# A change to a kernel

A Trainium2 kernel in raw Bass. Each change is traced through the code before it is run; then its result is given, and at the end why.

## The inputs

From the reference program:

~~~python
D_MODEL = 2048
BATCH = 1
SEQ = 512
DEPTH = 1
DEC_BATCH = 8
DEC_SEQ = 4
PAST_LEN = 2048
PAGE_SIZE = 128
MIX_WIDTH = D_MODEL
NSA_HEAD_DIM = 64
NSA_HEADS = (3 * MIX_WIDTH // 4) // NSA_HEAD_DIM
NSA_KV_HEADS = 4
NSA_GROUP = NSA_HEADS // NSA_KV_HEADS
CMP_STRIDE = 16
CMP_LEN = 2 * CMP_STRIDE
SEL_LEN = 64
SEL_TOP_N = 16
NSA_WINDOW = 512
DIL_HEAD_DIM = 128
DIL_CONFIGS = ((128, 1), (512, 4), (2048, 16))
DIL_GROUPS = len(DIL_CONFIGS)
DIL_HEADS = (MIX_WIDTH // 4) // DIL_HEAD_DIM
N_ATT_HEADS = NSA_HEADS + DIL_GROUPS * DIL_HEADS
NUM_BUCKETS = 32
MAX_DISTANCE = 128
N_EXPERT_GROUPS = 4
EXPERTS_PER_GROUP = 4
N_EXPERTS = N_EXPERT_GROUPS * EXPERTS_PER_GROUP
TOP_K_EXPERT = 2
D_EXPERT = D_MODEL // 8
Q_BLOCK = 128
ALPHA = (2 * DEPTH) ** 0.25
BETA = (8 * DEPTH) ** -0.25
IN_Q_NSA = NSA_HEADS * NSA_HEAD_DIM
IN_KV_NSA = 6 * NSA_KV_HEADS * NSA_HEAD_DIM
IN_GATE = NSA_HEADS * 3
IN_DIL = DIL_GROUPS * DIL_HEADS * DIL_HEAD_DIM
NEG = -1e30
TINY = 1e-30
~~~

The reference program's inputs, by name, type and shape:

~~~text
x_prompt: float32 [1, 512, 2048]
x_sample: float32 [8, 4, 2048]
cache_nsa: float32 [1, 160, 128, 4, 4, 64]
cache_nsa_win: float32 [1, 8, 512, 2, 4, 64]
cache_dil0: float32 [1, 8, 128, 2, 4, 128]
cache_dil1: float32 [1, 8, 512, 2, 4, 128]
cache_dil2: float32 [1, 8, 2048, 2, 4, 128]
page_table: int32 [8, 16]
c_prompt: float32 [1, 2048]
c_sample: float32 [8, 2048]
rel_bias: float32 [32, 36]
w_ada: float32 [1, 2048, 12288]
b_ada: float32 [1, 12288]
w_in: float32 [1, 2048, 7752]
cmp_pool: float32 [1, 2, 32, 4]
w_o: float32 [1, 2048, 2048]
ln_g: float32 [1, 2, 2048]
ln_b: float32 [1, 2, 2048]
w_router_group: float32 [1, 2048, 4]
b_router_group: float32 [1, 4]
w_router_expert: float32 [1, 2048, 16]
b_router_expert: float32 [1, 16]
w_gate_up: float32 [1, 16, 2048, 512]
w_down: float32 [1, 16, 256, 2048]
~~~

## The kernel

This version passes the check below. Parts that the changes do not touch are left out, as marked.

~~~python
import math
from contextlib import ExitStack
import numpy as np
import concourse.bass as bass
from concourse import mybir
F32 = mybir.dt.float32
U32 = mybir.dt.uint32
I32 = mybir.dt.int32
ALU = mybir.AluOpType
ACT = mybir.ActivationFunctionType
AX = mybir.AxisListType
P = 128
D = 2048
KT = D // P
SEQ = 512
DB, DS = 8, 4
NS = DB * DS
TOK = SEQ + NS
TT = [(t * P, min(P, TOK - t * P)) for t in range((TOK + P - 1) // P)]
NTT = len(TT)
PAST = 2048
PAGE = 128
N_PAGES = PAST // PAGE
HD, NH, KV, G = 64, 24, 4, 6
DHD, DH, NG = 128, 4, 3
# ... lines 26 to 32 left out
C_DV = C_DK + NG * DH * DHD
COLS = C_DV + NG * DH * DHD
BLK = 512
NBLK = (COLS + BLK - 1) // BLK
LASTW = COLS - (NBLK - 1) * BLK
NE, DE = 16, 256
# ... lines 39 to 45 stand in the diff
NEG = -1e30
TINY = 1e-30
FORCED = 1e4
EPS = 1e-5
R_NSA = 1023
# ... lines 51 to 66 left out
def shape_tables():
# ... lines 68 to 117 left out
    tabs["real"] = (row < TOK).astype(np.float32)
    pair = np.stack([row, TOK + row], 1) + 1.0
    tabs["pair_no"] = np.where(row[:, None, :] < TOK, pair, 0.0).reshape(P, 2 * NTT).astype(np.float32)
    steps = np.concatenate([i(P), i(NE), HOME + GR * i(14)])
    tabs["steps"] = np.broadcast_to(steps, (P, P + NE + 14)).astype(np.float32).copy()
    tabs["first"] = np.broadcast_to(np.arange(16, 0, -1), (P, 16)).astype(np.float32).copy()
    return tabs
class Prog:
    def __init__(self, nc, ins, outs):
        self.nc, self.i, self.o = nc, ins, outs
        self.ctx = ExitStack()
        self.phase = None
        self.ring = self.sb("ring", [P, 4, 8, BLK])
        self.xt = self.sb("xt", [P, KT, TOK])
        self.ident = self.sb("ident_sb", [P, P])
        self.dilT = self.sb("dilT", [P, DH, NS])
# ... lines 134 to 139 stand in the diff
        self.tab_out = self.sem("tab_out")
        self.last_in = self.sem("last_in")
        self.pairs_in = [self.sem(f"pairs_in{t}") for t in range(4)]
        self.router_in = self.sem("router_in")
        self.mods_out = self.sem("mods_out")
        self.banks = [self.ctx.enter_context(nc.psum_tensor(f"bank{i}", [P, 512], F32)) for i in range(8)]
        self.proj = nc.dram_tensor("proj", [TOK, COLS], F32).ap()
        self.modd = nc.dram_tensor("modd", [9, 4 * D], F32).ap()
        self.mods = nc.dram_tensor("mods", [NS, 4 * D], F32).ap()
        self.od = nc.dram_tensor("od", [NG, SEQ, DH, 130], F32).ap()
        self.x1d = nc.dram_tensor("x1d", [TOK, D], F32).ap()
        self.hd = nc.dram_tensor("hd", [TOK, D], F32).ap()
        self.pairs = nc.dram_tensor("pairs", [2 * TOK, D], F32).ap()
# ... lines 153 to 155 left out
    def sb(self, name, shape, dt=F32, ctx=None):
        return (ctx or self.ctx).enter_context(self.nc.sbuf_tensor(name, shape, dt))
    def sem(self, name, ctx=None):
        sem = self.nc.alloc_semaphore(name)
        if ctx is not None:
            if self.phase is not ctx:
                self.phase, own = ctx, []
                self.own = own
                ctx.callback(self.nc.all_engine_barrier)
                ctx.callback(lambda: self.nc.clear_and_free_semaphores(own))
            self.own.append(sem)
        return sem
    def load_half(self, eng, slot, w, row0, col0, width=BLK, wait=None):
        if wait is not None:
            eng.wait_ge(self.ring_used, wait)
        src = w[row0:row0 + 8 * P, bass.ds(col0, width)].rearrange("(t p) c -> p t c", p=P)
        eng.dma_start(self.ring[:, slot, :, 0:width], src).then_inc(self.ring_full[slot], 16)
def load_ada(R, eng, w_ada, b, kp, slot, wait):
    if wait is not None:
        eng.wait_ge(R.ring_used, wait)
    src = w_ada[2 * kp * P:2 * (kp + 1) * P, bass.ds(b * D, D)].rearrange("(t p) c -> p t c", p=P)
    eng.dma_start(R.ring[:, slot, :, :].rearrange("p (t k) c -> p t (k c)", t=2), src).then_inc(R.ring_full[slot], 16)
def ada_product(pe, R, ct, bank, kp, slot):
    for t in range(2):
        for j in range(4):
            last = pe.matmul(bank[32 * j:32 * j + 32, :], ct[:, 2 * kp + t, :], R.ring[:, slot, 4 * t + j, :],
                             start=(kp == 0 and t == 0), stop=(kp == 7 and t == 1))
    last.then_inc(R.ring_used, 1)
def phase_ada(R, M, w_ada, w_in, rown, rowd, tblq, work):
    nc, I = R.nc, R.i
    NB = ADA_FIRST
    CB = 2 * KT // 4
    mod, ct = M["mod"], M["ct"]
    with ExitStack() as ctx:
# ... lines 190 to 207 left out
        mod_done = R.sem("mod_done", ctx)
# ... lines 209 to 211 left out
        block = ctx.enter_context(nc.Block())
        ps_mod, ps_x, ps_b = R.banks[0:2], R.banks[2:4], R.banks[4:6]
        NC = (B_COLS + 511) // 512
        bw = [min(512, B_COLS - 512 * c) for c in range(NC)]
        @block.sync
# ... lines 217 to 226 stand in the diff
                eng.dma_start(ohs[:, c % 2, :, 0:bw[c]], I["oh_smp"].rearrange("p (q c) -> p q c", q=DS)[:, :, 512 * c:512 * c + bw[c]]).then_inc(oh_in[c % 2], 16)
            spread_bias_rows(R, rown, rowd, eng)
            eng.dma_start(cs[0:1, :], I["c_prompt"]).then_inc(c_in, 16)
            eng.dma_start(cs[1:9, :], I["c_sample"]).then_inc(c_in, 16)
            eng.dma_start(R.ident[:, :], I["ident"]).then_inc(id_in, 16)
            for t, (t0, n) in enumerate(TT):
                if t >= 2:
                    eng.wait_ge(xT_ps, 4 * (t - 1))
                src = I["x_prompt"][0, t0:t0 + n, :] if t < 4 else I["x_sample"].rearrange("b q d -> (b q) d")
# ... lines 236 to 245 left out
            for j in range(4):
                src = I["b_ada"].rearrange("a (b j c) -> a j b c", b=6, j=4)[:, j]
                eng.dma_start(mod[32 * j:32 * j + 9, :, :], src.to_broadcast([9, 6, BLK])).then_inc(b_in, 16)
            eng.wait_ge(R.tab_out, 32)
        @block.scalar
        def _(act):
            act.wait_ge(c_in, 32)
            act.activation(cs[:, :], cs[:, :], ACT.Silu).then_inc(silu_done, 1)
            for t, (t0, n) in enumerate(TT):
                for j in range(4):
                    u = 4 * t + j
                    act.wait_ge(xT_ps, u + 1)
                    act.activation(R.xt[:, 4 * j:4 * j + 4, t0:t0 + n],
                                   ps_x[u % 2][:, 0:4 * n].rearrange("p (k n) -> p k n", n=n), ACT.Copy).then_inc(xT_done, 1)
        @block.tensor
        def _(pe):
# ... lines 262 to 267 left out
            def x_transposes(t, j):
                t0, n = TT[t]
# ... lines 270 to 284 left out
            for n in range(8 * NB):
                if 3 <= n < 3 + 2 * NC and n % 2:
                    sample_bias((n - 3) // 2)
                pe.wait_ge(R.ring_full[n % 4], 16 * (n // 4) + 16)
# ... lines 289 to 293 left out
            pe.wait_ge(mod_done, NB)
# ... lines 295 to 299 left out
        def _(dve):
            def modulation(b):
                dve.wait_ge(R.ring_used, 8 * b + 8)
                dve.tensor_tensor(mod[:, b, :], ps_mod[b][:, :], mod[:, b, :], ALU.add).then_inc(mod_done, 1)
            dve.memset(ct[:, :, :], 0.0).then_inc(ct_zero, 1)
            dve.memset(mod[:, :, :], 0.0).then_inc(ct_zero, 1)
            dve.wait_ge(ct_ps, 1)
            dve.wait_ge(ct_zero, 2)
            dve.tensor_copy(ct[:, :, 0:9], ps_mod[0][:, 0:9 * KT].rearrange("p (k n) -> p k n", n=9)).then_inc(ct_ready, 1)
# ... lines 309 to 314 left out
            for b in range(1, NB):
                modulation(b)
# ... lines 317 to 319 left out
            def cols_of(b):
                return modt[:, b * KT:(b + 1) * KT, :].rearrange("p (j c) r -> p j c r", j=4)
# ... lines 322 to 325 left out
            for k in range(KT):
                dve.tensor_scalar(R.xt[:, k, 0:SEQ], R.xt[:, k, 0:SEQ], modt[:, KT + k, 0:1], modt[:, k, 0:1],
                                  ALU.mult, ALU.add)
            for w in range(2):
                dve.tensor_copy(sc_s[:, w, :, :].rearrange("p k (b q) -> p k b q", q=DS),
                                modt[:, w * KT:(w + 1) * KT, 1:9].unsqueeze(3).to_broadcast([P, KT, DB, DS])).then_inc(sc_done, 1)
            xs = R.xt[:, :, SEQ:TOK]
            dve.wait_ge(sc_done, 2)
# ... lines 334 to 451 stand in the diff
def phase_bias_rows(R, rown, rowd, tblq, w_ada, work):
    nc, I = R.nc, R.i
    with ExitStack() as ctx:
        rowid = R.sb("rowid_sb", [P, 1], ctx=ctx)
# ... lines 456 to 532 left out
def phase_nsa_prompt(R, W, w_o):
    nc, I = R.nc, R.i
# ... lines 535 to 539 left out
    with ExitStack() as ctx:
        ring = R.ring[:, :, :, :].rearrange("p a b c -> p (a b c)")
# ... lines 542 to 583 left out
        def _(eng):
# ... lines 585 to 590 left out
            eng.dma_start(gn.rearrange("p (t c) -> p t c", t=4), R.proj[0:SEQ, C_GATE:C_GATE + 72].rearrange("(t p) c -> p t c", p=P)).then_inc(s["gate_in"], 16)
            for p in range(NPAIR):
                if p >= 2:
                    eng.wait_ge(s["psB" if p > 2 else "c_ps"], 6 * (p - 3) + 1 if p > 2 else 1)
                eng.dma_start(qn[p % 2], R.proj[0:SEQ, p * P:(p + 1) * P].rearrange("(t p) c -> p t c", p=P)).then_inc(s[f"q_in{p % 2}"], 16)
# ... lines 596 to 606 left out
        def _(pe):
# ... lines 608 to 637 left out
            def scores(n):
# ... lines 639 to 647 left out
                for k in ((0, 1) if kind is None else (kind,)):
                    c0 = 0 if kind is not None else P * (i + 1) * k
# ... lines 650 to 703 left out
            def values(p, x):
                kv = p // 3
                if x == 0:
                    pe.wait_ge(s["eA"], evA(6 * p + 6))
                    pe.wait_ge(s["eB"], evB(6 * p + 6))
                    if p >= 2:
                        pe.wait_ge(s["o_done"], p - 1)
                    for h in range(2):
                        at = slice(32 * h, 32 * h + 31)
                        pe.matmul(ps_o[p % 2][64 * h:64 * h + 64, :], vc[at, kv, :], ecT[p % 2][at, :], start=True, stop=False, skip_group_check=True)
                    return
                for k, kt in (((0, 2), (1, 2)), ((0, 1), (0, 3)), ((1, 1), (1, 3)), ((0, 0),), ((1, 0),))[x - 1]:
                    for h in range(2):
                        last = pe.matmul(ps_o[p % 2][64 * h:64 * h + 64, kt * P:SEQ], vn[:, k, kt, kv * HD:kv * HD + HD],
                                         eT[p % 2][:, h, k, 4 * kt:10 + kt:3, :], start=False, stop=(x == 5), skip_group_check=True)
                if x == 5:
                    last.then_inc(s["pv"], 1)
# ... lines 721 to 734 left out
        def _(dve):
# ... lines 736 to 752 left out
            def add_bias(n):
                p, t = n // 6, n % 6
                i, kind = ROW[t]
                w, c0 = P * (i + 1), 384 - P * i
# ... lines 757 to 895 left out
def copy_old_rows(R, eng, b):
    I, O = R.i, R.o
    eng.dma_start(flat_rows(O[5], b, 0, 508, 16), flat_rows(I["cache_nsa_win"], b, 4, 512, 16)).then_inc(R.copied, 16)
    for g, (win, a) in enumerate(((128, 16), (512, 32), (2048, 128))):
        eng.dma_start(flat_rows(O[7 + 2 * g], b, 0, win - 4, a), flat_rows(I[f"cache_dil{g}"], b, 4, win, a)).then_inc(R.copied, 16)
def copy_late(R, eng, part):
    I, O = R.i, R.o
    last = DB - 1
# ... lines 904 to 915 left out
        for kv, c0 in enumerate((C_DK, C_DV)):
# ... lines 917 to 941 left out
    nc, I = R.nc, R.i
# ... lines 943 to 1102 left out
def merge_weights(dve, m, lse, w, tot, ready, wait_act, chain):
# ... lines 1104 to 1112 left out
    for g in range(NG):
        ins = dve.tensor_tensor(w[:, g], lse[:, g], tot, ALU.subtract)
# ... lines 1115 to 1119 left out
    for g in range(NG):
        ins = dve.tensor_tensor(w[:, g], w[:, g], tot, ALU.mult)
    link(ins)
    return step[0]
def phase_dil_merge(R):
    nc = R.nc
    with ExitStack() as ctx:
# ... lines 1127 to 1155 left out
        def _(dve):
            n = merge_weights(dve, oc[:, :, :, 128], lse[:, :, :], w[:, :, :], tot[:, :], s["dve"],
                              lambda k: dve.wait_ge(s["act"], k), s["chain"])
            for g in range(NG):
                ins = dve.tensor_tensor(oc[:, g, :, 0:DHD], oc[:, g, :, 0:DHD], w[:, g, :].unsqueeze(2).to_broadcast([P, 16, DHD]), ALU.mult)
# ... lines 1161 to 1168 left out
S_SEL, S_SNEW, S_WIN, S_WNEW, S_CMP = 0, PAST, PAST + NS, PAST + NS + 512, PAST + 2 * NS + 512
# ... lines 1170 to 1173 left out
    eng.indirect_dma_start(out=pages[:, g, :], out_offset=None, in_=R.i["cache_nsa"].rearrange("l n t a h d -> (l n t) (a h d)"),
                           in_offset=bass.IndirectOffsetOnAxis(ap=at, axis=0)).then_inc(done[g // 4], 16)
def gather_even_pages(R, eng, pages, g0, g1):
    for g in range(g0, g1):
        gather_page(R, eng, pages, g, R.idx_all[:, g:g + 1], R.even_pages)
def phase_nsa_sample(R, even_pages):
    nc, I = R.nc, R.i
    with ExitStack() as ctx:
        ring = R.ring[:, :, :, :].rearrange("p a b c -> p (a b c)")
        xt = R.xt[:, :, :].rearrange("p a b -> p (a b)")
# ... lines 1184 to 1218 left out
        CK = ("sel0", "cmp", "sel1", "sel2", "sel3", "win")
        CR = 64
        done = lambda n: n + 1 + CR
        b0, kt_b, s_b, sm, pt_b = B[0], B[1:3], B[3:5], B[5], B[6:8]
        width = lambda k: P - 1 if CK[k] == "cmp" else 512
        PT = [("cmp", S_CMP, P - 1), ("win", S_WIN, 512), ("winn", S_WNEW, NS)] + \
             [(f"sel{c}", 512 * c, 512) for c in range(4)] + [("seln", S_SNEW, NS)]
        with nc.Block() as block:
# ... lines 1227 to 1244 left out
            def _(eng):
                for pr in range(2):
                    for par in range(2):
                        c0 = (2 * pr + par) * G * HD
# ... lines 1249 to 1265 left out
            def _(pe):
# ... lines 1267 to 1320 left out
                def transpose_p(it, bb, x):
                    r = 8 * (2 * it + bb) + x
                    name, c0, n = PT[x]
# ... lines 1324 to 1333 left out
                def values(it, bb, x, first, end):
                    r = 8 * (2 * it + bb) + x
                    name, c0, n = PT[x]
                    if name not in ("winn", "seln"):
                        pe.wait_ge(s["pt_ready"], done(r + 1 if name in ("win", "sel3") else r))
                    for t in range((n + P - 1) // P):
                        w = min(P, n - t * P)
                        for kv in range(KV):
                            if name == "cmp":
                                v = kcn[0:P - 1, 256 + 64 * kv:320 + 64 * kv]
                            elif name == "win":
                                v = win[bb][:, t, 256 + 64 * kv:320 + 64 * kv]
                            elif name == "winn" or name == "seln":
                                v = skv[:, 5 if name == "winn" else 3, 64 * kv:64 * kv + 64]
                            else:
                                v = pages[bb][:, 4 * int(name[3]) + t, 768 + 64 * kv:832 + 64 * kv]
                            last = pe.matmul(sm[32 * kv:32 * kv + 32, 256:320], pts[x % 2][0:w, t * P + 32 * kv:t * P + 32 * kv + 32], v,
                                             start=(first and t == 0), stop=(end and (t + 1) * P >= n))
                    return last
# ... lines 1353 to 1590 left out
def phase_dil_sample(R):
    nc, I = R.nc, R.i
# ... lines 1593 to 1596 left out
    with ExitStack() as ctx:
        xt = R.xt[:, :, :].rearrange("p a b -> p (a b)")
# ... lines 1599 to 1616 left out
        st = {n: R.sb("d_" + n, [P, NG], ctx=ctx) for n in ("m", "nm", "den", "lse", "w", "rd")}
# ... lines 1618 to 1748 left out
        def _(dve):
# ... lines 1750 to 1803 left out
            for g in range(NG):
                ins = dve.tensor_scalar(e[:, g, :], e[:, g, :], st["w"][:, g:g + 1], None, ALU.mult)
# ... lines 1806 to 1816 left out
def wo_quarters(pe, R, slot, nb, half):
    for k in range(8):
        for j in range(4):
            last = pe.matmul(R.banks[7][32 * j:32 * j + 32, nb * P:(nb + 1) * P], R.xt[:, 8 * half + k, SEQ:TOK],
                             R.ring[:, slot, k, P * j:P * j + P], start=(half == 0 and k == 0), stop=(half == 1 and k == 7),
                             skip_group_check=True)
# ... lines 1823 to 1825 left out
def phase_wo_norm(R, W, w_o, first, next_loads):
    nc, I = R.nc, R.i
    NB = D // BLK
    HALF = D // 2
    xs_rows = I["x_sample"].rearrange("b q d -> (b q) d")
    with ExitStack() as ctx:
# ... lines 1832 to 1886 left out
        def _(pe):
            def product(u, t, nb, free):
                sl = 2 * (nb % 2)
                if u >= 5:
                    pe.wait_ge(s["evac"], u - 4)
                for k in range(KT):
                    mm = pe.matmul(u_bank[u % 5][:, :], R.xt[:, k, t * P:(t + 1) * P], R.ring[:, sl + k // 8, k % 8, :],
                                   start=(k == 0), stop=(k == KT - 1))
                    if free and k % 8 == 7:
                        mm.then_inc(R.ring_used, 1)
                return mm
# ... lines 1898 to 1907 left out
            def logits(t, ready, count):
                t0, n = TT[t]
# ... lines 1910 to 1912 left out
                for k in range(KT):
                    last = pe.matmul(R.banks[7][0:n, 20 * t:20 * t + 20], R.xt[:, k, t0:t0 + n], W["wr"][:, k, :], start=(k == 0), stop=(k == KT - 1),
                                     skip_group_check=True)
                return last
            for u in range(2 * NB):
# ... lines 1918 to 1922 left out
                if t == 1:
                    for half in range(2):
                        mm = wo_quarters(pe, R, 2 * (nb % 2) + half, nb, half)
                        mm.then_inc(R.ring_used, 1)
            for u in range(2 * NB, 4 * NB):
# ... lines 1928 to 1933 left out
                mm = product(u, t, nb, t == 3)
# ... lines 1935 to 1959 left out
        def _(dve):
            dve.memset(eps[:, :], EPS).then_inc(s["eps"], 1)
            def evac(u, t, nb):
# ... lines 1963 to 2118 left out
def pair_views(R):
    ring = R.ring[:, :, :, :].rearrange("p a b c -> p (a b c)")
# ... lines 2121 to 2139 left out
        for n, src in (("lng", "ln_g"), ("lnb", "ln_b")):
            eng.dma_start(four("f" + n)[q], R.i[src][0, 1:2, :].rearrange("t (n j c) -> j t n c", j=4, c=P)[j].to_broadcast([NS, D // BLK, P])).then_inc(R.last_in, 16)
def phase_last_norm(R, W, outs):
    nc, I = R.nc, R.i
    NB = D // BLK
# ... lines 2145 to 2278 left out
def phase_router(R, W):
    nc, I = R.nc, R.i
    BIG = 1e30
    NP = 2 * NTT
    with ExitStack() as ctx:
        lg = R.sb("lg", [P, NTT, 20], ctx=ctx)
        br, first, before, real, pair_no, steps = (W[n] for n in ("br", "first", "before", "real", "pair_no", "steps"))
# ... lines 2286 to 2294 left out
        extra, home = (R.sb(f"rt_e{i}", [P, 16], ctx=ctx) for i in range(2))
# ... lines 2296 to 2301 left out
        prod = R.sb("rt_prod", [P, 2, NTT, 16], ctx=ctx)
# ... lines 2303 to 2469 left out
def phase_experts(R, W, w_gu, w_dn, first):
# ... lines 2471 to 2474 left out
    with ExitStack() as ctx:
# ... lines 2476 to 2486 left out
        def slot(n, c):
# ... lines 2488 to 2500 left out
        def _(eng):
            eng.wait_ge(R.mods_out, 16)
            for j in range(NE):
                for half in range(2 if j >= 2 else 0):
                    eng.wait_ge(R.ring_used, gu_done(j - 2) - 1 + half)
                    sl = 2 * (j % 2) + half
                    eng.dma_start(R.ring[:, sl, :, :], w_gu[j].rearrange("(p t) c -> p t c", p=P)[:, 8 * half:8 * half + 8, :]).then_inc(R.ring_full[sl], 16)
# ... lines 2508 to 2510 left out
            eng.wait_ge(R.ring_used, gu_done(NE - 1))
# ... lines 2512 to 2514 left out
            for t, f in enumerate(pair_views(R)):
                for i in range(2):
                    eng.dma_start(f[i], R.pairs[i * TOK + t * P:i * TOK + (t + 1) * P, :]).then_inc(R.pairs_in[t], 16)
        @block.gpsimd
        def _(eng):
            def gather(j):
                if j >= 2:
                    eng.wait_ge(s["hsT_ps"], 4 * (j - 2) + 4)
                eng.indirect_dma_start(out=hs[j % 2][:, :], out_offset=None, in_=R.hd,
                                       in_offset=bass.IndirectOffsetOnAxis(ap=own[:, 0, j:j + 1], axis=0),
                                       bounds_check=TOK - 1, oob_is_err=False).then_inc(s[f"hs_in{j % 2}"], 16)
            def scatter(j):
                eng.wait_ge(s["y_done"], 4 * j + 4)
                eng.indirect_dma_start(out=R.pairs, out_offset=bass.IndirectOffsetOnAxis(ap=own[:, 1, j:j + 1], axis=0),
                                       in_=y[j % 2][:, :], in_offset=None,
                                       bounds_check=2 * TOK - 1, oob_is_err=False).then_inc(s[f"y_out{j % 2}"], 16)
# ... lines 2531 to 2538 left out
            def near(j):
                for q in range(2):
                    if j:
                        eng.wait_ge(R.ring_used, gu_done(j - 1) - 1 + q)
# ... lines 2543 to 2546 left out
            def far(n):
                x, r = n // 3, n % 3
                if n < 2:
                    eng.wait_ge(R.ring_used, gu_done(NE - 1))
# ... lines 2551 to 2587 left out
        def _(pe):
# ... lines 2589 to 2600 left out
            def gate_up(j, half):
# ... lines 2602 to 2605 left out
                if j < NE:
                    pe.wait_ge(R.ring_full[2 * (j % 2) + half], 16 * (first + j // 2) + 16)
# ... lines 2608 to 2611 left out
                    last.then_inc(R.ring_used, 1)
# ... lines 2613 to 2662 left out
        def _(act):
            for j in range(NGT):
# ... lines 2665 to 2671 left out
                act.activation(hidT[j % 2][:, :, :].rearrange("p f r -> p (f r)"), x_bank[:, 0:2 * P], ACT.Copy).then_inc(s["hidT_done"], 1)
                if j >= 2:
                    act.wait_ge(s[f"y_out{j % 2}"], 16 * (j // 2))
                for c in range(4):
                    act.wait_ge(s["dn"], 4 * j + c + 1)
                    act.activation(y[j % 2][:, c * BLK:(c + 1) * BLK], d_bank[c][:, :], ACT.Copy).then_inc(s["y_done"], 1)
        @block.vector
        def _(dve):
            def evac(j, g):
# ... lines 2681 to 2684 left out
            for g in range(4):
                evac(0, g)
            for j in range(NGT):
                if j + 1 < NGT:
                    evac(j + 1, 0)
                    evac(j + 1, 1)
                dve.wait_ge(s["silu"], j + 1)
                if j >= 2:
                    dve.wait_ge(s["hidT_ps"], j - 1)
                dve.tensor_tensor(hid[j % 2][:, :], sg[j % 2][:, :], gu_bank[:, DE:2 * DE], ALU.mult).then_inc(s["hid"], 1)
                if j + 1 < NGT:
                    evac(j + 1, 2)
                    evac(j + 1, 3)
def build(nc, ins, outs):
# ... lines 2699 to 2705 stand in the diff
            eng.wait_ge(R.ring_used, wait + s)
            src = w_gu[s // 2].rearrange("(p t) c -> p t c", p=P)[:, 8 * (s % 2):8 * (s % 2) + 8, :]
            eng.dma_start(R.ring[:, s, :, :], src).then_inc(R.ring_full[s], 16)
    with R.ctx:
        with ExitStack() as c2:
# ... lines 2711 to 2714 left out
            even_pages = R.sb("even_pages", [P, N_PAGES, 1024], ctx=c1)
            with ExitStack() as c:
                M = {"mod": R.sb("mod", [P, 6, BLK], ctx=c), "ct": R.sb("ct", [P, KT, 32], ctx=c)}
                with ExitStack() as c0:
                    rown = R.sb("rown", [NH, R_NSA], ctx=c0)
                    rowd = R.sb("rowd", [DH, NG, R_DIL], ctx=c0)
                    tblq = R.sb("tblq", [NBKT + 1, DS, P], ctx=c0)
# ... lines 2722 to 2733 stand in the diff
            phase_dil_prompt(R)
            phase_dil_merge(R)
            W = {"tab_view": lambda h: hankel(R.rown, h, W_NSA)}
            phase_nsa_prompt(R, W, w_o)
        with ExitStack() as c:
            W = {"gw": R.sb("gw", [P, 2, NTT], ctx=c), "own": R.sb("own", [P, 2, NGT], U32, ctx=c), "gidx": R.sb("gidx", [P, 2, NGR], U32, ctx=c),
                 "didx": R.sb("didx", [P, NGR], U32, ctx=c)}
            with ExitStack() as c3:
                W.update({n: R.sb("rt_" + n, shape, ctx=c3) for n, shape in (("wr", [P, KT, 20]), ("br", [P, 20]), ("first", [P, 16]), ("before", [P, P]),
                                                                              ("real", [P, NTT]), ("pair_no", [P, 2 * NTT]), ("steps", [P, P + NE + 14]))})
                phase_wo_norm(R, W, w_o, wo_at, load_gu)
                phase_router(R, W)
            W["wd"] = R.sb("wd", [P, 2, 2, D], ctx=c)
            W["gwd"] = R.sb("gwd", [P, 2, D], ctx=c)
            W["n2_lng"] = R.sb("n2_lng", [P, D], ctx=c)
# ... lines 2749 to 2754 left out
def kernel(**inputs):
# ... lines 2756 to 2760 left out
    arrays, ins = {}, {}
    for name, a in {**inputs, **shape_tables()}.items():
        a = _np.ascontiguousarray(a)
        arrays[f"in_{name}"] = a
        ins[name] = nc.dram_tensor(f"in_{name}", a.shape, _mybir.dt.from_np(a.dtype), kind="ExternalInput").ap()
# ... lines 2766 to 2769 left out
~~~

## The check

Each version is built for the chip and then run in the instruction-level simulator with its race detector on. The run must end, and the outputs must be finite and agree with the reference within bounds. A version can fail by a data race, a semaphore race, a deadlock, NaN or inf, wrong values, a read of memory that it has not written, or a refusal by the build. The simulator fills memory that was never written with NaN and refuses most reads of bytes that still belong to an earlier tile. The race detector takes semaphore waits and drains, with what follows from them, as order. Queue order serves between TensorE's matmuls and transposes, except in the row-tile case below; on another engine it does not order a compute instruction's write after an earlier compute instruction's read, whatever the distance. It also counts as data races, when nothing orders them, two engines on one PSUM bank and 32-partition quadrant, reads included; two matmuls from different row tiles of one tiling mode into one bank and quadrant; and two Pool instructions in which different Q7 cores both read or both write the same 16 partitions, the cores being counted from each operand's start partition. A wait on an engine's compute instruction covers its earlier compute instructions. Most reads of SBUF or PSUM bytes last written under another tensor's name are refused, padding included.

## Change 1, to the kernel above

~~~diff
--- before.py
+++ after.py
@@ -39,7 +39,7 @@
 HOME, GR = 96, 32
 NGR = 28
 NFAR = (NGR - NE) // 4
-PAGES_FIRST = 13
+PAGES_FIRST = 10
 ADA_FIRST = 2
 NGT = NE + NFAR
 ALPHA = 2 ** 0.25
@@ -134,6 +134,10 @@
         self.nsaT = self.xt[:, 12, 0:12 * NS].rearrange("p (k t) -> p k t", k=12)
         self.ring_full = [self.sem(f"ring_full{s}") for s in range(4)]
         self.ring_used = self.sem("ring_used")
+        self.upper_in = self.sem("upper_in")
+        self.lower_in = [self.sem(f"lower_in{i}") for i in range(2)]
+        self.narrow_in = self.sem("narrow_in")
+        self.ada_in = [self.sem(f"ada_in{i}") for i in range(2)]
         self.even_pages = [self.sem(f"even_pages{c}") for c in range(4)]
         self.copied = self.sem("copied")
         self.copied_late = self.sem("copied_late")
@@ -217,10 +221,15 @@
         def _(eng):
             for n in range(4, 8 * NB):
                 load_ada(R, eng, w_ada, n // 8, n % 8, n % 4, n - 3)
-            for s in range(2):
-                R.load_half(eng, s, w_in, s * 8 * P, 0, wait=8 * NB - 3 + s)
-            for s in range(2, 4):
-                load_ada(R, eng, w_ada, NB, s - 2, s, 8 * NB - 3 + s)
+            eng.wait_ge(R.ring_used, 8 * NB - 3)
+            load_narrow(R, eng, w_in)
+            eng.wait_ge(R.ring_used, 8 * NB - 2)
+            for p in range(2):
+                load_ada_rows(R, eng, w_ada, p)
+            eng.wait_ge(R.ring_used, 8 * NB - 1)
+            load_upper(R, eng, w_in, 1)
+            eng.wait_ge(R.ring_used, 8 * NB)
+            load_lower(R, eng, w_in, 1)
         @block.gpsimd
         def _(eng):
             def one_hots(c):
@@ -334,118 +343,274 @@
             dve.tensor_tensor(xs, xs, sc_s[:, 1, :, :], ALU.mult).then_inc(sc_done, 1)
             dve.wait_ge(sc_done, 3)
             dve.tensor_tensor(xs, xs, sc_s[:, 0, :, :], ALU.add)
-def sample_quarters(pe, R, lhs, k0, slot, width, start, stop):
-    q = width // 4
-    for k in range(8):
-        for j in range(4):
-            last = pe.matmul(R.banks[NTT - 1][32 * j:32 * j + 32, 0:q], lhs[:, k0 + k, SEQ:TOK], R.ring[:, slot, k, q * j:q * j + q],
-                             start=(start and k == 0), stop=(stop and k == 7))
-    return last
-def store_quarters(eng, out, stage, nb, width, stored):
+UPPER, LOWER, ADA = 2, (0, 3), 1
+def narrow_view(R):
+    return R.ring[:, LOWER[0], :, :].rearrange("p k c -> p (k c)")[:, 0:KT * LASTW].rearrange("p (k c) -> p k c", c=LASTW)
+def load_narrow(R, eng, w_in):
+    src = w_in[:, (NBLK - 1) * BLK:COLS].rearrange("(t p) c -> p t c", p=P)
+    eng.dma_start(narrow_view(R), src).then_inc(R.narrow_in, 16)
+def load_upper(R, eng, w_in, it):
+    src = w_in[0:D // 2, (it - 1) * BLK:it * BLK].rearrange("(t p) c -> p t c", p=P)
+    eng.dma_start(R.ring[:, UPPER, :, :], src).then_inc(R.upper_in, 16)
+def load_lower(R, eng, w_in, it):
+    src = w_in[D // 2:D, (it - 1) * BLK:it * BLK].rearrange("(t p) c -> p t c", p=P)
+    eng.dma_start(R.ring[:, LOWER[it % 2], :, :], src).then_inc(R.lower_in[it % 2], 16)
+def load_ada_rows(R, eng, w_ada, p):
+    b, kc = ADA_FIRST + p // KT, p % KT
+    eng.dma_start(R.ring[:, ADA, 4 * (p % 2):4 * (p % 2) + 4, :].rearrange("p k c -> p (k c)"),
+                  w_ada[kc * P:(kc + 1) * P, b * D:(b + 1) * D]).then_inc(R.ada_in[p % 2], 16)
+def store_quarters(eng, out, stage, col0, width, stored):
     q = width // 4
     for j in range(4):
-        eng.dma_start(out[SEQ:TOK, bass.ds(nb * BLK + q * j, q)], stage[32 * j:32 * j + 32, 0:q]).then_inc(stored, 16)
-def phase_proj(R, M, w_ada, w_in, first, beside, even_pages):
+        eng.dma_start(out[SEQ:TOK, col0 + q * j:col0 + q * j + q], stage[32 * j:32 * j + 32, 0:q]).then_inc(stored, 16)
+def phase_proj(R, M, w_ada, w_in, beside, even_pages):
     nc = R.nc
-    NB = 6 - ADA_FIRST
+    NPC = (6 - ADA_FIRST) * KT
+    HB = BLK // 2
     mod, ct = M["mod"], M["ct"]
+    pieces = {0: []}
+    for it in range(1, NBLK):
+        p0 = sum(len(x) for x in pieces.values())
+        pieces[it] = list(range(p0, p0 + (5 if it <= NPC - 4 * (NBLK - 1) else 4)))
     with ExitStack() as ctx:
-        stage = [even_pages[:, PAGES_FIRST:N_PAGES, :].rearrange("p g c -> p (g c)")[:, 0:NTT * BLK].rearrange("p (t c) -> p t c", c=BLK),
-                 R.sb("proj_stage", [P, NTT, BLK], ctx=ctx)]
-        done = R.sem("proj_done", ctx)
-        evac = R.sem("proj_evac", ctx)
-        mod_done = R.sem("proj_mod_done", ctx)
+        ep = even_pages[:, :, :].rearrange("p g c -> p (g c)")
+        T1, T2, T3, T4 = (ep[:, 2048 * a:2048 * a + 2048].rearrange("p (k c) -> p k c", c=HB) for a in (0, 1, 2, 5))
+        S1, S2, S4 = (ep[:, 2048 * a:2048 * a + 2048].rearrange("p (k q n) -> p k q n", k=8, q=2) for a in (3, 4, 6))
+        xq = R.xt[:, :, 0:SEQ].rearrange("p k (q i n) -> p k q i n", q=2, i=2)
+        A11, A12, A21, A22 = xq[:, 0:8, :, 0, :], xq[:, 8:16, :, 0, :], xq[:, 0:8, :, 1, :], xq[:, 8:16, :, 1, :]
+        S3 = A21
+        extra = R.sb("proj_stage", [P, 2048 + 2 * P], ctx=ctx)
+        stage = [ep[:, 14336:16384].rearrange("p (t c) -> p t c", c=BLK), extra[:, 0:2048].rearrange("p (t c) -> p t c", c=BLK)]
+        smp = [extra[:, 2048 + P * a:2048 + P * a + P] for a in range(2)]
+        prod = R.sem("pj_prod", ctx)
+        ada_used = R.sem("pj_ada_used", ctx)
+        copied = R.sem("pj_copied", ctx)
+        summed = R.sem("pj_summed", ctx)
+        s_made = R.sem("pj_s_made", ctx)
+        mod_done = R.sem("pj_mod_done", ctx)
         modd_out = R.sem("modd_out", ctx)
-        stored = [R.sem(f"proj_out{i}", ctx) for i in range(2 * NTT)]
-        stage_free = R.sem("proj_stage_free", ctx)
+        stored = [[R.sem(f"pj_out{a}{t}", ctx) for t in range(NTT)] for a in range(2)]
+        stage_free = R.sem("pj_stage_free", ctx)
         block = ctx.enter_context(nc.Block())
-        mod_bank = R.banks[5:7]
-        def rounds(eng, body):
-            with eng.Fori(0, NB - 1) as b:
-                for r in range(4):
-                    body(b, r, BLK)
-            for r in range(4):
-                body(NB - 1, r, BLK if r < 3 else LASTW)
+        bank = [[R.banks[3 * q + i] for i in range(3)] for q in range(2)]
+        smp_bank, mod_bank = R.banks[6], R.banks[7]
+        upper = R.ring[:, UPPER, :, :]
+        B11, B12 = upper[:, :, 0:HB], upper[:, :, HB:BLK]
+        def lower(it, c):
+            return R.ring[:, LOWER[it % 2], :, HB * c:HB * c + HB]
+        def prod_at(it, i):
+            return 15 * it + i
+        def summed_at(it, i):
+            return 10 * it + i
+        def copied_at(it, i):
+            return 9 * it + i
         @block.sync
         def _(eng):
-            def load(b, r, width):
-                it = 4 * b + r
-                used = 4 * (first + it) - 3
-                for s in range(2):
-                    R.load_half(eng, s, w_in, s * 8 * P, it * BLK, width, wait=used + s)
-                for s in range(2, 4):
-                    load_ada(R, eng, w_ada, b + ADA_FIRST, 2 * r + s - 2, s, used + s)
-            for r in range(1, 4):
-                load(0, r, BLK)
-            with eng.Fori(1, NB - 1) as b:
-                for r in range(4):
-                    load(b, r, BLK)
-            for r in range(4):
-                load(NB - 1, r, BLK if r < 3 else LASTW)
+            def load_ada_next(c):
+                if c + 2 < NPC:
+                    eng.wait_ge(ada_used, c + 1)
+                    load_ada_rows(R, eng, w_ada, c + 2)
+            for it in range(1, NBLK):
+                more = it + 1 < NBLK
+                if more:
+                    eng.wait_ge(prod, prod_at(it - 1, 13))
+                    if it >= 2:
+                        eng.wait_ge(summed, summed_at(it - 2, 10))
+                    load_lower(R, eng, w_in, it + 1)
+                load_ada_next(pieces[it][0])
+                if more:
+                    eng.wait_ge(prod, prod_at(it, 5))
+                    eng.wait_ge(summed, summed_at(it - 1, 7))
+                    load_upper(R, eng, w_in, it + 1)
+                for c in pieces[it][1:]:
+                    load_ada_next(c)
         @block.tensor
         def _(pe):
-            def body(b, r, width):
-                it = 4 * b + r
-                for s in range(2):
-                    pe.wait_ge(R.ring_full[s], 16 * (first + it) + 16)
-                    for t, (t0, n) in enumerate(TT):
-                        if s == 0:
-                            pe.wait_ge(evac, NTT * it + t + 1)
-                        if t == NTT - 1:
-                            mm = sample_quarters(pe, R, R.xt, 8 * s, s, width, s == 0, s == 1)
-                            break
-                        for k in range(8):
-                            mm = pe.matmul(R.banks[t][0:n, 0:width], R.xt[:, 8 * s + k, t0:t0 + n], R.ring[:, s, k, 0:width],
-                                           start=(s == 0 and k == 0), stop=(s == 1 and k == 7))
-                        if s == 1:
-                            mm.then_inc(done, 1)
-                    mm.then_inc(R.ring_used, 1)
-                if r == 0:
-                    pe.wait_ge(mod_done, b + 1)
-                for s in range(2, 4):
-                    pe.wait_ge(R.ring_full[s], 16 * (first + it) + 16)
-                    ada_product(pe, R, ct, mod_bank[0], 2 * r + s - 2, s)
-            pe.sem_inc(evac, NTT)
-            pe.sem_inc(mod_done, 1)
-            rounds(pe, body)
+            def ada(c):
+                kc = c % KT
+                if kc == 0 and c > 0:
+                    pe.wait_ge(mod_done, c // KT)
+                pe.wait_ge(R.ada_in[c % 2], 16 * (c // 2) + 16)
+                for j in range(4):
+                    last = pe.matmul(mod_bank[32 * j:32 * j + 32, :], ct[:, kc, :], R.ring[:, ADA, 4 * (c % 2) + j, :], start=(kc == 0), stop=(kc == KT - 1))
+                last.then_inc(ada_used, 1)
+            def product(q, i, a, b, start):
+                for k in range(8):
+                    last = pe.matmul(bank[q][i][:, 0:HB], a[:, k, q, :], b[:, k, :], start=(start and k == 0), stop=(k == 7), skip_group_check=True)
+                last.then_inc(prod, 1)
+            pe.wait_ge(R.narrow_in, 16)
+            w = narrow_view(R)
+            for t in range(4):
+                for k in range(KT):
+                    last = pe.matmul(R.banks[t][:, 0:LASTW], R.xt[:, k, t * P:(t + 1) * P], w[:, k, :], start=(k == 0), stop=(k == KT - 1))
+                last.then_inc(prod, 1)
+            n = LASTW // 4
+            for k in range(KT):
+                for j in range(4):
+                    last = pe.matmul(smp_bank[32 * j:32 * j + 32, 0:n], R.xt[:, k, SEQ:TOK], w[:, k, n * j:n * j + n], start=(k == 0), stop=(k == KT - 1))
+            last.then_inc(prod, 11)
+            for it in range(1, NBLK):
+                beside_ada = list(pieces[it])
+                pe.wait_ge(R.upper_in, 16 * it)
+                for q in range(2):
+                    pe.wait_ge(copied, copied_at(it - 1, 8 + q))
+                    product(q, 0, A11, B11, True)
+                ada(beside_ada.pop(0))
+                pe.wait_ge(R.lower_in[it % 2], 16 * ((it + 1) // 2))
+                for q in range(2):
+                    pe.wait_ge(summed, summed_at(it - 1, 1 + q))
+                    product(q, 1, A12, lower(it, 0), True)
+                for k in range(KT):
+                    w = upper if k < 8 else R.ring[:, LOWER[it % 2], :, :]
+                    for j in range(4):
+                        last = pe.matmul(smp_bank[32 * j:32 * j + 32, 0:P], R.xt[:, k, SEQ:TOK], w[:, k % 8, P * j:P * j + P], start=(k == 0), stop=(k == KT - 1))
+                last.then_inc(prod, 1)
+                ada(beside_ada.pop(0))
+                if it == 1:
+                    pe.wait_ge(s_made, 4)
+                pe.wait_ge(summed, summed_at(it - 1, 3))
+                for q in range(2):
+                    pe.wait_ge(summed, summed_at(it - 1, 8 + q))
+                    product(q, 2, S1, T1, True)
+                pe.wait_ge(summed, summed_at(it - 1, 6))
+                for q in range(2):
+                    pe.wait_ge(copied, copied_at(it, 1 + q))
+                    product(q, 0, S2, T2, False)
+                ada(beside_ada.pop(0))
+                pe.wait_ge(summed, summed_at(it - 1, 7))
+                for q in range(2):
+                    pe.wait_ge(copied, copied_at(it, 6 + q))
+                    product(q, 0, S3, T3, False)
+                if len(beside_ada) == 2:
+                    ada(beside_ada.pop(0))
+                for q in range(2):
+                    pe.wait_ge(copied, copied_at(it, 4 + q))
+                    product(q, 2, S4, lower(it, 1), False)
+                ada(beside_ada.pop(0))
+                pe.wait_ge(summed, summed_at(it - 1, 10))
+                for q in range(2):
+                    pe.wait_ge(summed, summed_at(it, 4 + q))
+                    product(q, 0, A22, T4, False)
         @block.scalar
         def _(act):
-            def body(b, r, width):
-                it = 4 * b + r
+            act.wait_ge(stage_free, 1)
+            for t in range(4):
+                act.wait_ge(prod, t + 1)
+                act.activation(stage[0][:, t, 0:LASTW], R.banks[t][:, 0:LASTW], ACT.Copy).then_inc(copied, 1)
+            act.wait_ge(prod, prod_at(0, 15))
+            act.activation(smp[0][:, 0:LASTW // 4], smp_bank[:, 0:LASTW // 4], ACT.Copy).then_inc(copied, 5)
+            for it in range(1, NBLK):
+                st = stage[it % 2]
                 act.wait_ge(stage_free, it + 1)
-                for t, (t0, n) in enumerate(TT):
-                    w_ = width
-                    if t < NTT - 1:
-                        act.wait_ge(done, (NTT - 1) * it + t + 1)
-                    else:
-                        act.wait_ge(R.ring_used, 4 * (first + it) + 2)
-                        n, w_ = P, width // 4
-                    act.activation(stage[r % 2][0:n, t, 0:w_], R.banks[t][0:n, 0:w_], ACT.Copy).then_inc(evac, 1)
-            rounds(act, body)
+                for q in range(2):
+                    act.wait_ge(prod, prod_at(it, 1 + q))
+                    act.activation(st[:, 2 * q, 0:HB], bank[q][0][:, 0:HB], ACT.Copy).then_inc(copied, 1)
+                act.wait_ge(prod, prod_at(it, 5))
+                act.activation(smp[it % 2][:, :], smp_bank[:, 0:P], ACT.Copy).then_inc(copied, 1)
+                for q in range(2):
+                    act.wait_ge(prod, prod_at(it, 6 + q))
+                    act.activation(st[:, 2 * q + 1, HB:BLK], bank[q][2][:, 0:HB], ACT.Copy).then_inc(copied, 1)
+                for q in range(2):
+                    act.wait_ge(prod, prod_at(it, 8 + q))
+                    act.activation(st[:, 2 * q, HB:BLK], bank[q][0][:, 0:HB], ACT.Copy).then_inc(copied, 1)
+                for q in range(2):
+                    act.wait_ge(prod, prod_at(it, 14 + q))
+                    act.activation(st[:, 2 * q + 1, 0:HB], bank[q][0][:, 0:HB], ACT.Copy).then_inc(copied, 1)
         @block.vector
         def _(dve):
-            with dve.Fori(0, NB) as b:
-                dve.wait_ge(R.ring_used, 4 * first + 16 * b + 16)
-                cols = mod[:, bass.ds(b + ADA_FIRST, 1), :].rearrange("p a c -> p (a c)")
-                dve.tensor_tensor(cols, mod_bank[0][:, :], cols, ALU.add).then_inc(mod_done, 1)
+            def modulation(b):
+                dve.wait_ge(ada_used, KT * b + KT)
+                cols = mod[:, b + ADA_FIRST, :]
+                dve.tensor_tensor(cols, mod_bank[:, :], cols, ALU.add).then_inc(mod_done, 1)
+            def make_T1(it, n):
+                dve.wait_ge(R.upper_in, 16 * it)
+                dve.tensor_tensor(T1, B12, B11, ALU.subtract).then_inc(summed, n)
+            def make_T2(it, n):
+                dve.wait_ge(R.lower_in[it % 2], 16 * ((it + 1) // 2))
+                dve.wait_ge(summed, summed_at(it - 1, 3))
+                dve.tensor_tensor(T2, lower(it, 1), T1, ALU.subtract).then_inc(summed, n)
+            def make_T3(it, n):
+                dve.tensor_tensor(T3, lower(it, 1), B12, ALU.subtract).then_inc(summed, n)
+            def make_T4(it, n):
+                dve.wait_ge(summed, summed_at(it - 1, 6))
+                dve.tensor_tensor(T4, lower(it, 0), T2, ALU.subtract).then_inc(summed, n)
+            dve.tensor_tensor(S1, A21, A22, ALU.add).then_inc(s_made, 1)
+            make_T1(1, 3)
+            dve.wait_ge(s_made, 1)
+            dve.tensor_tensor(S2, S1, A11, ALU.subtract).then_inc(s_made, 1)
+            make_T2(1, 3)
+            make_T3(1, 1)
+            dve.wait_ge(s_made, 2)
+            dve.tensor_tensor(S4, A12, S2, ALU.subtract).then_inc(s_made, 1)
+            make_T4(1, 3)
+            dve.wait_ge(prod, 4)
+            dve.tensor_tensor(S3, A11, A21, ALU.subtract).then_inc(s_made, 1)
+            for it in range(1, NBLK):
+                st = stage[it % 2]
+                more = it + 1 < NBLK
+                if pieces[it][0] % KT == 0 and pieces[it][0] > 0:
+                    modulation(pieces[it][0] // KT - 1)
+                for q in range(2):
+                    dve.wait_ge(prod, prod_at(it, 3 + q))
+                    dve.wait_ge(copied, copied_at(it, 1 + q))
+                    dve.tensor_tensor(st[:, 2 * q, 0:HB], st[:, 2 * q, 0:HB], bank[q][1][:, 0:HB], ALU.add).then_inc(summed, 1)
+                if pieces[it][1] % KT == 0:
+                    modulation(pieces[it][1] // KT - 1)
+                dve.wait_ge(prod, prod_at(it, 7))
+                if more:
+                    make_T1(it + 1, 1)
+                else:
+                    dve.sem_inc(summed, 1)
+                for q in range(2):
+                    dve.wait_ge(prod, prod_at(it, 10 + q))
+                    dve.wait_ge(copied, copied_at(it, 4 + q))
+                    c22 = st[:, 2 * q + 1, HB:BLK]
+                    dve.tensor_tensor(c22, c22, bank[q][0][:, 0:HB], ALU.add).then_inc(summed, 1)
+                if more:
+                    make_T2(it + 1, 1)
+                    make_T3(it + 1, 1)
+                else:
+                    dve.sem_inc(summed, 2)
+                for q in range(2):
+                    dve.wait_ge(prod, prod_at(it, 12 + q))
+                    dve.wait_ge(copied, copied_at(it, 6 + q))
+                    c12 = st[:, 2 * q, HB:BLK]
+                    dve.tensor_tensor(c12, c12, bank[q][2][:, 0:HB], ALU.add).then_inc(summed, 1)
+                if more:
+                    dve.wait_ge(prod, prod_at(it, 15))
+                    make_T4(it + 1, 1)
+            modulation(NPC // KT - 1)
         @block.gpsimd
         def _(eng):
-            def body(b, r, width):
-                it = 4 * b + r
-                for t, (t0, n) in enumerate(TT):
-                    eng.wait_ge(evac, NTT * it + t + 1 + NTT)
-                    out = stored[(r % 2) * NTT + t]
-                    if t == NTT - 1:
-                        store_quarters(eng, R.proj, stage[r % 2][:, t, :], it, width, out)
-                        break
-                    eng.dma_start(R.proj[t0:t0 + n, bass.ds(it * BLK, width)], stage[r % 2][0:n, t, 0:width]).then_inc(out, 16)
+            def all_stored(it):
                 for t in range(NTT):
-                    eng.wait_ge(stored[(r % 2) * NTT + t], (32 * b + 16 * (r // 2) + 16) * (4 if t == NTT - 1 else 1))
+                    eng.wait_ge(stored[it % 2][t], (64 if t == NTT - 1 else 16) * (it // 2 + 1))
                 eng.sem_inc(stage_free, 1)
-                beside(eng, b, r)
             eng.sem_inc(stage_free, 2)
-            rounds(eng, body)
-            eng.wait_ge(mod_done, NB + 1)
+            c0 = (NBLK - 1) * BLK
+            for t in range(4):
+                eng.wait_ge(copied, t + 1)
+                eng.dma_start(R.proj[t * P:(t + 1) * P, c0:COLS], stage[0][:, t, 0:LASTW]).then_inc(stored[0][t], 16)
+            eng.wait_ge(copied, copied_at(0, 9))
+            store_quarters(eng, R.proj, smp[0], c0, LASTW, stored[0][NTT - 1])
+            all_stored(0)
+            for it in range(1, NBLK):
+                st, out, c0 = stage[it % 2], stored[it % 2], (it - 1) * BLK
+                eng.wait_ge(copied, copied_at(it, 3))
+                store_quarters(eng, R.proj, smp[it % 2], c0, BLK, out[NTT - 1])
+                if it == NBLK - 1:
+                    eng.wait_ge(prod, prod_at(it, 11))
+                    gather_even_pages(R, eng, even_pages, 0, PAGES_FIRST)
+                for q in range(2):
+                    eng.wait_ge(summed, summed_at(it, 8 + q))
+                    eng.dma_start(R.proj[2 * q * P:2 * q * P + P, c0:c0 + BLK], st[:, 2 * q, :]).then_inc(out[2 * q], 16)
+                for q in range(2):
+                    eng.wait_ge(copied, copied_at(it, 8 + q))
+                    eng.wait_ge(summed, summed_at(it, 4 + q))
+                    eng.dma_start(R.proj[2 * q * P + P:2 * q * P + 2 * P, c0:c0 + BLK], st[:, 2 * q + 1, :]).then_inc(out[2 * q + 1], 16)
+                all_stored(it)
+                beside(eng, it)
+            eng.wait_ge(mod_done, NPC // KT)
             for j in range(4):
                 eng.dma_start(R.modd.rearrange("r (b j c) -> j r b c", b=4, j=4)[j], mod[32 * j:32 * j + 9, ADA_FIRST:6, :]).then_inc(modd_out, 16)
             eng.wait_ge(modd_out, 64)
@@ -2699,7 +2864,7 @@
     R = Prog(nc, ins, outs)
     w_in, w_o, w_gu, w_dn = ins["w_in"][0], ins["w_o"][0], ins["w_gate_up"][0], ins["w_down"][0]
     proj_at = ADA_FIRST * 2
-    wo_at = proj_at + NBLK
+    wo_at = proj_at
     gu_at = wo_at + D // BLK
     def load_gu(eng, wait):
         for s in range(4):
@@ -2722,12 +2887,10 @@
                     work = even_pages[:, :, :].rearrange("p g c -> p (g c)")
                     phase_bias_rows(R, rown, rowd, tblq, ins["w_ada"][0], work)
                     phase_ada(R, M, ins["w_ada"][0], w_in, rown, rowd, tblq, work)
-                def beside(eng, b, r):
-                    if r == 0 or r == 2 and not isinstance(b, int):
-                        copy_old_rows(R, eng, 2 * b + r // 2)
-                    if r == 0 and isinstance(b, int):
-                        gather_even_pages(R, eng, even_pages, 0, PAGES_FIRST)
-                phase_proj(R, M, ins["w_ada"][0], w_in, proj_at, beside, even_pages)
+                def beside(eng, it):
+                    if it % 2 and it < NBLK - 1:
+                        copy_old_rows(R, eng, it // 2)
+                phase_proj(R, M, ins["w_ada"][0], w_in, beside, even_pages)
             phase_nsa_sample(R, even_pages)
             c1.close()
             phase_dil_sample(R)
~~~

### Trace

1. Hunks in order.
 - `PAGES_FIRST` 13→10.
 - New semaphores `upper_in`, `lower_in[2]`, `narrow_in`, `ada_in[2]`.
 - `phase_ada` sync: ring prefetch becomes narrow (slot 0), ada rows (slot 1), upper (slot 2), lower (slot 3).
 - `phase_proj`: rewritten as a seven-product scheme with S/T buffers in `even_pages`, S3 in `xt`, banks 0-5 for products, 6 for samples, 7 for ada; semaphores `prod`, `copied`, `summed`, `s_made`, `ada_used`.
 - `build`: `wo_at = proj_at`, and `beside(eng, it)`.

2. Constants. COLS = 1536+1536+72+3·1536 = 7752, so NBLK = 16 and LASTW = 72. NTT = 5. NPC = 64; blocks 1-4 take 5 pieces, 5-15 take 4: 20+44 = 64.

3. Ring handover. Do the prefetches overwrite live slots? The ada loads n = 12..15 use slots 0..3, and product n lifts `ring_used` to n+1. The waits 13, 14, 15, 16 precede slots 0, 1, 2, 3 in turn. `ring_used` ends at 16 = 4·`wo_at`, and each slot has had four fills, so `wo_at` = 4 agrees with both counts.

4. Load counts. `lower_in[it % 2]` is awaited at 16·((it+1)//2): it 1→16 on index 1, it 2→16 on index 0, it 3→32 on index 1. `load_lower(it+1)` waits for `prod_at(it-1, 13)` and `summed_at(it-2, 10)`, covering the PE readers and T4's read of the old block. At it=1 it takes slot 0 from the narrow block; `prod` ≥ 13 is reached only at 15. `load_upper` waits for product 5 and for T3's sum 7. Ada piece c+2 waits for `ada_used` c+1.

5. Algebra. With T4 = B21−T2: C11 = P1+P2; bank 0 holds U2 = P1+S2T2, then U3 with S3T3; C22 = P5+U3; C12 = U2+P5+S4B22; C21 = U3+A22T4. The copies and adds put these in `st[2q]` and `st[2q+1]`, matching row tiles 2q and 2q+1. The values are right.

6. Counters per block. `prod`: 1,2 P1; 3,4 P2; 5 sample; 6,7 S1T1; 8,9 S2T2; 10,11 S3T3; 12,13 S4B22; 14,15 A22T4. `copied`: 9. `summed`: 1,2 C11; 3 T1; 4,5 C22; 6 T2; 7 T3; 8,9 C12; 10 T4. The narrow block pads to 15 and 9, and the setup pads `summed` to 3+3+1+3 = 10.

7. PSUM. Bank 0/3 takes P1 again after `copied_at(it-1, 8+q)`, S2T2 after `copied` 1+q, S3T3 after 6+q, A22T4 after `summed_at(it, 4+q)`. Bank 2/5 follows `summed_at(it-1, 8+q)` and then `copied` 4+q. Bank 1/4 follows `summed_at(it-1, 1+q)`. Bank 7 is guarded by `mod_done`: c=16 is `pieces[4][1]`, c=32 is `pieces[8][0]`, c=48 is `pieces[12][0]`, each matched by a `modulation` call. Each reuse has its wait.

8. Setup. S3 overwrites A21 in `xt`: `prod` ≥ 4 ends the narrow prompt reads, and S1's read was awaited through `s_made`. PE waits for `s_made` 4 at it=1.

9. Vector rewrites. T2(it+1) overwrites T2(it), which `make_T4(it)` read. Is that read finished? `make_T2` waits for `summed_at(it, 3)`, a count that cannot be reached without T4(it)'s increment, so that wait closes it. T1's rewrite waits for product 7, and product 6 waited for `summed_at(it-1, 8+q)`, past T2's increment.

10. Stores. `stage_free` starts at 2, and block `it` needs it+1, so the stores of it−2 are done. The `stored` thresholds 16·(it//2+1), and 64 times for quarters, fit. `beside` copies rows for odd it 1..13, giving b = 0..6 as in the old code.

11. Early gather. At it=15, Pool runs `eng.wait_ge(prod, prod_at(it, 11))` and then `gather_even_pages(R, eng, even_pages, 0, PAGES_FIRST)`. It writes pages 0-9, elements 0..10239: T1, T2, T3, S1 and S2. T2 is elements 2048..4095, pages 2 and 3. PE's reads of all five end at product 11. Who else reads T2? `make_T4(15)`, run by Vector at the end of its it=14 turn: `dve.tensor_tensor(T4, lower(it, 0), T2, ALU.subtract)`, after `prod_at(14, 15)` = 225, raising `summed` to 150.

12. Does `prod` ≥ 236 imply that read has ended? PE's it=15 waits before product 11 are `summed` 141, 142, 143, 148, 149, 146 and 147; the wait for 150, `summed_at(it-1, 10)`, stands only before product 14. Scalar's copies wait for `prod` and `stage_free`. Sync's last `summed` waits are 130 and 137. No `mod_done` wait falls at it=15. Pool's own earlier waits are `summed` 148 and 149 for block 14, then `copied_at(15, 3)`. None reaches 150. Vector's later wait for `prod` 11 is on Vector and orders nothing for Pool.

13. So the gather's writes to pages 2 and 3 and Vector's read of T2 have no order between them. In time the read normally ends many products earlier, but the order rests only on waits. T1's last vector read, `make_T2(15)`, is covered by 146, and T4 lies at 10240, above the gather.

14. A second place: the last block pads with `dve.sem_inc(summed, 1)` and `dve.sem_inc(summed, 2)`. The Trainium skill's PSUM page says that a sequencer-only increment can fire before earlier engine work completes. If `sem_inc` is of that kind, the padding of 2 could help PE's wait for 154 to pass before the C22 adds finish. Whether `sem_inc` drains is not printed, so this remains possible rather than shown.

15. Space: `proj_stage` shrinks from 2560 to 2304 floats per partition. The S/T operands are fp32 SBUF at partition 0 and legal for Vector and PE.

16. Weighing. The gather against `make_T4(15)` is unordered on every schedule, because no wait in the chain reaches `summed` 150; it is met when the gather is issued at it=15. The padding increments come second. The forecast is a data race in SBUF on `even_pages`. The remaining doubt is whether the detector credits an order from an already higher `summed` value.

Verdict before the run: it fails with a data race (chance of passing: 24 in 100).

### Result

The version failed with a data race.

~~~text
RaceCondition: Single-core race (core 0)
WRITE(even_pages) without proper synchronization with prior op READ(even_pages) which is DVE instruction #195, but this WRITE is only synchronized with DVE instructions through #194. The current op is SDMA packets on SWDGE queue 0 (qPoolDynamic) engines 0,1,2,3,4,5,6,7,8,9,10,11,12,13,14,15 (#175 on engine 0).
Prior Instruction I-4960 : DVE TensorTensor wait:S[pj_summed]>=146 out=[dt.float32@even_pages_set+10240:[[16384, 128], [1, 2048]]] in=[dt.float32@ring_set+12288:[[16384, 128], [512, 8], [1, 256]], dt.float32@even_pages_set+2048:[[16384, 128], [1, 2048]]] op=AluOpType.subtract  update:S[pj_summed]++1
Current Instruction I-5342 :  PL DMACopy out=[dt.float32@even_pages_set+2048:[[16384, 128], [1, 1024]]] in=[dt.float32@in_cache_nsa_set:[[1024, 20480], [1, 1024]], dt.uint32@idx_all_set+2:[[128, 128], [1, 1]], R[Pool_last_index_5340]] queue=qPoolDynamic mode=Copy oob_is_err=True cce_op=AluOpType.bypass single_packet=False ant_dge_precooked=False  update:S[even_pages0]+=16
~~~

## Trying a fix

Steps 11 to 13 found this fault. I-4960, Vector #195, is `make_T4(15)` reading T2 at element 2048; I-5342 is the gather of page 2, synchronized through Vector #194 only. Pool must wait for `summed` 150 before the first gather at `it` 15.

~~~diff
--- before.py
+++ after.py
@@ -601,4 +601,5 @@
                 if it == NBLK - 1:
                     eng.wait_ge(prod, prod_at(it, 11))
+                    eng.wait_ge(summed, summed_at(it - 1, 10))
                     gather_even_pages(R, eng, even_pages, 0, PAGES_FIRST)
                 for q in range(2):
~~~

The added wait asks for 150, the increment of `make_T4(15)`, so T2's last Vector read precedes every gathered page. That increment needs `prod` 225 and nothing from Pool's block 15, so no deadlock follows. The `dve.sem_inc` padding of `summed` in block 15 remains: if it can pass unfinished C22 adds, a second race may show at the waits for 154 and 155. Left-out later phases are a smaller doubt. Chance of passing: 77 in 100.

The patched version failed with a semaphore race.

~~~text
SemaphoreRace: Pool (I-5336) waits for semaphore $128 pj_summed >= 150, which can be met by DVE (I-4960) (incremented it to 150) and also by DVE (I-4960) (incremented it to 150), DVE (I-4963) (incremented it to 151), DVE (I-4966) (incremented it to 152), DVE (I-4968) (incremented it to 153), DVE (I-4971) (incremented it to 154): on hardware the wait may pass after either.
~~~

### A second try, on top of the first

The first fault is gone: the new wait orders the gather, and step 14's padding now shows. Pool's I-5336 asks for `summed` 150, the count of I-4960, `make_T4(15)`. The message also lists increments to 151 through 154; the one to 153, I-4968, is by count `dve.sem_inc(summed, 1)`. Before it Vector waits for `prod` 232, but that chain reaches only `summed` 149. If the bare increment does not wait for earlier Vector work, it can make 150 out of 149 before `make_T4(15)` ends. `dve.sem_inc(summed, 2)` likewise threatens the waits for 154 and 155. The padding must therefore ride on compute completions: C22 can raise 152 by 2 to 154, then by 3 to 157, leaving 158 and 159 to C12.

~~~diff
--- before.py
+++ after.py
@@ -560,16 +560,12 @@
                 if more:
                     make_T1(it + 1, 1)
-                else:
-                    dve.sem_inc(summed, 1)
                 for q in range(2):
                     dve.wait_ge(prod, prod_at(it, 10 + q))
                     dve.wait_ge(copied, copied_at(it, 4 + q))
                     c22 = st[:, 2 * q + 1, HB:BLK]
-                    dve.tensor_tensor(c22, c22, bank[q][0][:, 0:HB], ALU.add).then_inc(summed, 1)
+                    dve.tensor_tensor(c22, c22, bank[q][0][:, 0:HB], ALU.add).then_inc(summed, 1 if more else 2 + q)
                 if more:
                     make_T2(it + 1, 1)
                     make_T3(it + 1, 1)
-                else:
-                    dve.sem_inc(summed, 2)
                 for q in range(2):
                     dve.wait_ge(prod, prod_at(it, 12 + q))
~~~

With both bare increments gone, every rise of `summed` comes with the completion of a Vector add or subtract, so none can stand in for `make_T4(15)`. Block 15 counts 151, 152, 154, 157, 158, 159; the waits for 154, 155, 158 and 159 keep their producers, and nothing waits for 153. The setup already uses increments of 3. What weighs against passing is a fault in the later, left-out phases that these messages hid. Chance of passing: 80 in 100.

The patched version passed the check.

The pass confirms that the wait for 150, together with padding carried on the C22 adds, satisfies the check; the patched version was not run on a chip. It cures both faults, and the early gather stays; the added wait holds it only until `make_T4(15)` is done. The first forecast's "so T2's last Vector read precedes every gathered page" and the second try's "The first fault is gone: the new wait orders the gather" were false while `dve.sem_inc(summed, 1)` could stand in for that increment. The second try's "must therefore ride on compute completions" was too strict: a bare increment that is ordered after the increments that the wait counted is safe as well. The C22 hunk was not tested alone.

## Why change 1 failed

The rule for the first fault is the check's own: semaphore waits and drains, with what follows from them, give order between engines, and elapsed time does not. The Trainium skill's architecture page calls unsynchronized access to the same memory a real hazard. Before the change, no T2 lay in `even_pages`: the gather of pages 0 to 12 met no operand there, since the stage began at page `PAGES_FIRST`.

The second fault has its own rule. An increment that a wait did not count is safe when it is ordered after that wait, or after the increments that the wait counted. The bare padding was ordered after neither, so the added wait alone did not secure the read. The skill's PSUM page gives the ground: a sequencer's increment, with no wait or drain to cover that work, is no sign that earlier engine work has completed.

On a chip, eleven products stand between the T2 read and the gather, so harm is possible but unlikely (not run).

The trace in hindsight. The forecast was right. Steps 11 to 13 decided it: they named `make_T4(15)` reading T2, the gather on pages 2 and 3, and the missing 150.

Step 16's doubt, whether an already higher value is credited, is settled: no such order was credited.

Step 14's doubt about `dve.sem_inc` was well placed, and the second run bears it out, though at another wait than the step feared. It looked at the padding of 2 and the wait for 154; the race was shown at the new wait for 150, ahead of which the padding of 1 could count. The patched version has no bare padding on `summed`, so the feared case is gone too, but no run showed it by itself.

To carry over. When a DMA is moved earlier to overwrite scratch operands, list the readers of each on every engine, including those that build the next operand from it, and check that waits or drains before the DMA, with what follows from them, cover each reader. Check also that no increment which such a wait does not count, and which is ordered neither after the wait nor after the increments it counted, can make up the count.
